# Later loading of the bias table and convolution taps, and a later bias-row product, in the first layer's row loop

A Trainium2 kernel in Tile, reviewed for correctness before it was run.

## The reference

~~~python
import math
import jax, jax.numpy as jnp
from jax import lax
import numpy as np
D_MODEL = 1024
BATCH = 1
SEQ = 256
DEPTH = 2
HEAD_DIM = 64
N_ATT_HEADS = 8
ATT_WIDTH = N_ATT_HEADS * HEAD_DIM
N_CONV_GROUPS = 8
CONV_WIDTH = 512
MIX_WIDTH = ATT_WIDTH + CONV_WIDTH
IN_COLS = 4 * ATT_WIDTH + 4 * CONV_WIDTH
CONV_K = 3
DILATED_CONFIGS = ((128, 1), (512, 4), (2048, 16))
NUM_BUCKETS = 32
MAX_DISTANCE = 1024
Q_BLOCK = 128
EPS = 1e-6
kernel_name = "hymba_dilated_attn_shortconv_encoder"
def rms_norm(x, g):
    xf = x.astype(jnp.float32)
    y = xf * lax.rsqrt(jnp.mean(xf * xf, axis=-1, keepdims=True) + EPS)
    return (y * g.astype(jnp.float32)).astype(x.dtype)
def dilated_offsets(window, dilation):
    half = window // (2 * dilation)
    return jnp.arange(-half, half + 1, dtype=jnp.int32) * dilation
def t5_bucket(rel):
    nb = NUM_BUCKETS // 2
    max_exact = nb // 2
    ret = jnp.where(rel > 0, nb, 0)
    n = jnp.abs(rel)
    nf = jnp.maximum(n, 1).astype(jnp.float32)
    large = max_exact + (jnp.log(nf / max_exact) / math.log(MAX_DISTANCE / max_exact)
                         * (nb - max_exact)).astype(jnp.int32)
    large = jnp.minimum(large, nb - 1)
    return ret + jnp.where(n < max_exact, n, large)
def dilated_attention(q, k, v, rel_bias):
    B, S, H, hd = q.shape
    qf = (q.astype(jnp.float32) * (hd ** -0.5)).transpose(0, 2, 1, 3)
    kf = k.astype(jnp.float32).transpose(0, 2, 1, 3)
    vf = v.astype(jnp.float32).transpose(0, 2, 1, 3)
    offsets = [dilated_offsets(w, d) for (w, d) in DILATED_CONFIGS]
    biases = [rel_bias.astype(jnp.float32)[t5_bucket(o)].T for o in offsets]
    def block(n):
        start = n * Q_BLOCK
        qb = lax.dynamic_slice_in_dim(qf, start, Q_BLOCK, axis=2)
        pos = start + jnp.arange(Q_BLOCK, dtype=jnp.int32)
        lses, outs = [], []
        for off, bias in zip(offsets, biases):
            idx = pos[:, None] + off[None, :]
            valid = (idx >= 0) & (idx < S)
            idx = jnp.clip(idx, 0, S - 1)
            kg = jnp.take(kf, idx, axis=2)
            vg = jnp.take(vf, idx, axis=2)
            s = jnp.einsum('bhqd,bhqmd->bhqm', qb, kg) + bias[None, :, None, :]
            s = jnp.where(valid[None, None], s, -jnp.inf)
            lse = jax.nn.logsumexp(s, axis=-1)
            p = jnp.exp(s - lse[..., None])
            outs.append(jnp.einsum('bhqm,bhqmd->bhqd', p, vg))
            lses.append(lse)
        w = jax.nn.softmax(jnp.stack(lses, axis=0), axis=0)
        return jnp.sum(w[..., None] * jnp.stack(outs, axis=0), axis=0)
    o = lax.map(block, jnp.arange(S // Q_BLOCK, dtype=jnp.int32))
    return o.transpose(1, 0, 3, 2, 4).reshape(B, S, H * hd)
def short_conv(z, w):
    zp = jnp.pad(z, ((0, 0), (1, 1), (0, 0)))
    return zp[:, :-2] * w[0] + zp[:, 1:-1] * w[1] + zp[:, 2:] * w[2]
def setup_inputs(seed: int = 0) -> dict:
    key = jax.random.key(seed)
    ks = jax.random.split(key, 10)
    f32 = jnp.float32
    x = jax.random.normal(ks[0], (BATCH, SEQ, D_MODEL), f32)
    c = jax.random.normal(ks[1], (BATCH, D_MODEL), f32)
    w_ada = jax.random.normal(ks[2], (DEPTH, D_MODEL, 3 * D_MODEL), f32) * (0.5 * D_MODEL ** -0.5)
    b_ada = jax.random.normal(ks[3], (DEPTH, 3 * D_MODEL), f32) * 0.02
    pre_norm_g = 1.0 + 0.05 * jax.random.normal(ks[4], (DEPTH, D_MODEL), f32)
    w_in = jax.random.normal(ks[5], (DEPTH, D_MODEL, IN_COLS), f32) * (D_MODEL ** -0.5)
    conv_w = jax.random.normal(ks[6], (DEPTH, CONV_K, CONV_WIDTH), f32) * (CONV_K ** -0.5)
    rel_bias = jax.random.normal(ks[7], (NUM_BUCKETS, N_ATT_HEADS), f32) * 0.5
    w_out = jax.random.normal(ks[8], (DEPTH, MIX_WIDTH, D_MODEL), f32) * (MIX_WIDTH ** -0.5)
    post_norm_g = 1.0 + 0.05 * jax.random.normal(ks[9], (DEPTH, D_MODEL), f32)
    return {"x": x, "c": c, "w_ada": w_ada, "b_ada": b_ada, "pre_norm_g": pre_norm_g,
            "w_in": w_in, "conv_w": conv_w, "rel_bias": rel_bias, "w_out": w_out,
            "post_norm_g": post_norm_g}
def reference(x, c, w_ada, b_ada, pre_norm_g, w_in, conv_w, rel_bias, w_out, post_norm_g):
    B, S, _ = x.shape
    A, Cw = ATT_WIDTH, CONV_WIDTH
    c_act = jax.nn.silu(c)
    for l in range(DEPTH):
        mod = c_act @ w_ada[l] + b_ada[l]
        shift, scale, gate = jnp.split(mod, 3, axis=-1)
        h = rms_norm(x, pre_norm_g[l]) * (1.0 + scale[:, None, :]) + shift[:, None, :]
        proj = h @ w_in[l]
        q = proj[..., 0:A].reshape(B, S, N_ATT_HEADS, HEAD_DIM)
        k = proj[..., A:2 * A].reshape(B, S, N_ATT_HEADS, HEAD_DIM)
        v = proj[..., 2 * A:3 * A].reshape(B, S, N_ATT_HEADS, HEAD_DIM)
        g_att = proj[..., 3 * A:4 * A]
        o0 = 4 * A
        u = proj[..., o0:o0 + Cw]
        b_gate = proj[..., o0 + Cw:o0 + 2 * Cw]
        c_gate = proj[..., o0 + 2 * Cw:o0 + 3 * Cw]
        g_conv = proj[..., o0 + 3 * Cw:o0 + 4 * Cw]
        att = dilated_attention(q, k, v, rel_bias).astype(h.dtype) * jax.nn.silu(g_att)
        cnv = b_gate * short_conv(c_gate * u, conv_w[l]) * jax.nn.silu(g_conv)
        mix = jnp.concatenate([att, cnv], axis=-1) @ w_out[l]
        x = x + gate[:, None, :] * rms_norm(mix, post_norm_g[l])
    return x
_drawn_inputs = setup_inputs
def setup_inputs(seed=0):
    import zlib
    import numpy as np
    out = dict(_drawn_inputs(seed))
    spreads = {}
    factors = {}
    for name, (base, spread) in spreads.items():
        noise = np.random.default_rng([zlib.crc32(name.encode()), seed]).standard_normal(out[name].shape)
        drawn = base * np.exp(spread * noise) if base else spread * noise
        out[name] = __import__('jax').numpy.asarray(drawn.astype(out[name].dtype))
    for name, factor in factors.items():
        out[name] = (out[name] * factor).astype(out[name].dtype)
    return out
~~~

## The kernel before

This version passed the check below.

~~~python
import math
from contextlib import ExitStack
import numpy as np
import concourse.bass as bass
import concourse.tile as tile
from concourse import mybir
from concourse._compat import with_exitstack
F32 = mybir.dt.float32
F32R = mybir.dt.float32r
AF = mybir.ActivationFunctionType
ALU = mybir.AluOpType
P = 128
S = 256
D = 1024
KC = D // P
DEPTH = 2
HD = 64
NH = 8
AW = NH * HD
CW = 512
IN_COLS = 4 * AW + 4 * CW
EPS = 1e-6
NB = 32
MAXD = 1024
CONFIGS = ((128, 1), (512, 4), (2048, 16))
MASKED = -1e30
NT = S // P
WC = 256
GATE_AT = ((0, 3), (None, 1))
ROWS_AT = (6, 5)
MODS_AT = (1, 2, 4, 5)
HEAD_AT = ((2, 2, 3, 4, 5, 6, 6, 7), (0, 0, 1, 2, 3, 4, 5, 6))
LAST_SPLIT = (2, 0, 1, 3)
LAST_ORDER = "v store q0 k0 q1 k1 g"
OUT_K = (4, 6, 0, 2)
ROW_ORDER = "q0 q1 sums k0 cols k1 g v"
FIRST_ORDER = "qk sums bias cols lead g v"
MANUAL = {mybir.EngineType.PE, mybir.EngineType.Activation, mybir.EngineType.DVE}
LAST = ((0, 512, 1024), (0, 512, 768, 1024))
HEAT = (4, 4, 2, 2)
LEAD = (2, 1, 1, 1, 1, 0, 0, 0)
def bucket_rows():
    rel = np.arange(-(S - 1), S)[::-1]
    nb = NB // 2
    ex = nb // 2
    n = np.abs(rel)
    nf = np.maximum(n, 1).astype(np.float32)
    large = ex + (np.log(nf / np.float32(ex)) / np.float32(math.log(MAXD / ex)) * np.float32(nb - ex)).astype(np.int32)
    large = np.minimum(large, nb - 1)
    b = np.where(rel > 0, nb, 0) + np.where(n < ex, n, large)
    count = np.zeros(rel.shape, np.int64)
    for w, d in CONFIGS:
        count += (n % d == 0) & (n <= (w // (2 * d)) * d)
    rows = np.zeros((NB + 1, 2 * S), np.float32)
    rows[b, np.arange(rel.size)] = 1.0
    rows[NB, : rel.size] = np.where(count > 0, np.log(np.maximum(count, 1)), MASKED)
    return rows
@with_exitstack
def encoder_kernel(ctx, tc, x, c, w_ada, b_ada, pre_g, w_in, conv_w, rel_bias, w_out, post_g, rows, out):
    nc = tc.nc
    const = ctx.enter_context(tc.tile_pool(name="const", bufs=1))
    wp = ctx.enter_context(tc.tile_pool(name="wp", bufs=6))
    act = ctx.enter_context(tc.tile_pool(name="act", bufs=1))
    work = ctx.enter_context(tc.tile_pool(name="work", bufs=2))
    small = ctx.enter_context(tc.tile_pool(name="small", bufs=2))
    pm = ctx.enter_context(tc.tile_pool(name="pm", bufs=5, space=bass.MemoryType.PSUM))
    ps = ctx.enter_context(tc.tile_pool(name="ps", bufs=3, space=bass.MemoryType.PSUM))
    dram = ctx.enter_context(tc.tile_pool(name="dram", bufs=1, space=bass.MemoryType.DRAM))
    warm = const.tile([P, 1], F32, name="warm")
    nc.vector.memset(warm, 0.0)
    nc.scalar.activation(warm, warm, AF.Silu)
    ident = const.tile([P, P], F32, name="ident")
    nc.gpsimd.memset(ident, 1.0)
    nc.gpsimd.affine_select(ident, ident, pattern=[[1, P]], base=0, channel_multiplier=-1,
                            compare_op=ALU.is_equal, fill=0.0)
    neg_half = const.tile([P, 1], F32, name="neg_half")
    nc.gpsimd.memset(neg_half, -0.5)
    x_sb = act.tile([P, NT, D], F32, name="x_sb")
    x_v = x[0].rearrange("(t p) d -> p t d", p=P)
    for t in range(NT):
        nc.sync.dma_start(x_sb[:, t], x_v[:, t])
    vec = [work.tile([n, P], F32, name=f"vec{n}", tag="junk", bufs=3) for n in (8, 88)]
    nc.scalar.dma_start(vec[0], c[0].rearrange("(r p) -> r p", p=P))
    nc.scalar.dma_start(vec[1][0:48], b_ada.rearrange("l (r p) -> (l r) p", p=P))
    nc.gpsimd.dma_start(vec[1][48:64], pre_g.rearrange("l (r p) -> (l r) p", p=P))
    nc.gpsimd.dma_start(vec[1][64:88], conv_w.rearrange("l t (r p) -> (l t r) p", p=P))
    rb = const.tile([NB + 1, NH], F32, name="rb")
    nc.vector.memset(rb[NB:NB + 1], 1.0)
    nc.gpsimd.dma_start(rb[0:NB], rel_bias)
    rw = work.tile([NB + 1, 2 * S], F32, name="rw", tag="junk", bufs=3)
    nc.gpsimd.dma_start(rw, rows)
    pair = const.tile([P, 2], F32, name="pair")
    nc.vector.memset(pair, 0.0)
    for j in range(4):
        nc.vector.memset(pair[32 * j:32 * j + 1, j % 2:j % 2 + 1], 1.0)
    zeros = act.tile([P, WC], F32, name="zeros", tag="z")
    nc.vector.memset(zeros, 0.0)
    ones = const.tile([P, 32], F32, name="ones")
    nc.vector.memset(ones, 1.0)
    vt = const.tile([P, 96], F32, name="vt")
    c_rep = const.tile([P, KC, 32], F32, name="c_rep")
    scale1 = const.tile([P, DEPTH, KC], F32, name="scale1")
    def vectors(v, o):
        n = v.shape[0]
        vt_ps = ps.tile([P, n], F32, name="ps")
        nc.tensor.transpose(vt_ps, v, ident[:n, :n])
        nc.vector.tensor_copy(vt[:, o:o + n], vt_ps)
    u = const.tile([P, NH, 3 * P], F32, name="u")
    def bias_rows():
        t_ps = ps.tile([NH, 2 * S], F32, name="ps")
        nc.tensor.matmul(t_ps, rb, rw, start=True, stop=True)
        return t_ps
    def store_bias(t_ps):
        t_sb = work.tile([NH, 2 * S], F32, name="t_sb", tag="junk", bufs=3)
        nc.scalar.copy(t_sb, t_ps)
        t_dr = dram.tile([NH, 2 * S], F32, name="t_dr")
        nc.gpsimd.dma_start(t_dr, t_sb)
        return t_dr
    def load_bias(t_dr):
        src = t_dr[:]
        nc.sync.dma_start(u, bass.AP(tensor=src.tensor, offset=src.offset, ap=[[1, P], [2 * S, NH], [1, 3 * P]]))
    def split(raw, shape, parts=None):
        hi, lo = parts or [wp.tile(shape, F32R, name=n, bufs=6) for n in ("hi", "lo")]
        nc.scalar.copy(hi, raw)
        nc.vector.tensor_sub(lo, raw, hi.bitcast(F32))
        return hi, lo
    def load_cols(l, c0):
        raw = wp.tile([P, KC, WC], F32, name="raw")
        nc.sync.dma_start(raw, w_in[l].rearrange("(k p) n -> p k n", p=P)[:, :, c0:c0 + WC])
        return [split(raw[:, :, m * P:(m + 1) * P], [P, KC, P]) for m in range(2)]
    def load_behind(l, c0):
        with tc.issue_after(mod_act.ins), tc.issue_after(mod_dve.ins):
            return load_cols(l, c0)
    def load_raw(l, c0):
        raw = wp.tile([P, KC, WC], F32, name="raw")
        nc.sync.dma_start(raw, w_in[l].rearrange("(k p) n -> p k n", p=P)[:, :, c0:c0 + WC])
        return raw
    def split_part(raw, i):
        return split(raw[:, 4 * i:4 * i + 4, :], [P, 4, WC])
    def load_out(l, k0):
        raw = wp.tile([P, 2, D], F32, name="raw")
        nc.sync.dma_start(raw, w_out[l].rearrange("(k p) n -> p k n", p=P)[:, k0:k0 + 2, :])
        return [split(raw[:, i, :], [P, D]) for i in range(2)]
    def load_ada(l, c0, n):
        raw = wp.tile([P, KC, n], F32, name="raw")
        nc.sync.dma_start(raw, w_ada[l].rearrange("(k p) n -> p k n", p=P)[:, :, c0:c0 + n])
        return raw
    def sumsq(src, junk=None):
        if junk is None:
            junk = work.tile(list(src.shape), F32, name="junk", tag="junk", bufs=3)
        ms = small.tile([P, 1], F32, name="ms", bufs=6)
        nc.scalar.activation(junk, src, AF.Square, scale=1.0 / math.sqrt(D), accum_out=ms)
        return ms
    def rstd_of(*halves):
        me = small.tile([P, 1], F32, name="ms_eps", bufs=4)
        nc.gpsimd.tensor_scalar_add(me, halves[0], EPS)
        for part in halves[1:]:
            part_sum = small.tile([P, 1], F32, name="me", bufs=4)
            nc.gpsimd.tensor_add(part_sum, me, part)
            me = part_sum
        r = small.tile([P, 1], F32, name="rstd", bufs=4)
        last_rstd[0] = nc.gpsimd.tensor_tensor(r, me, neg_half, op=ALU.pow)
        return r
    last_rstd = [None]
    def x_rstd(t, tags=None):
        if tags:
            sq = act.tile([P, D], F32, name=f"sq{t}", tag=tags[t])
            sq = [sq[:, 0:512], sq[:, 512:]]
        else:
            sq = [work.tile([P, 512], F32, name="junk", tag="junk", bufs=3) for _ in range(2)]
        m0 = sumsq(x_sb[:, t, 0:512], sq[0])
        m1 = small.tile([P, 1], F32, name="ms", bufs=6)
        nc.vector.tensor_tensor_reduce(sq[1], x_sb[:, t, 512:], x_sb[:, t, 512:], scale=1.0 / D,
                                       scalar=EPS, op0=ALU.mult, op1=ALU.add, accum_out=m1)
        me = small.tile([P, 1], F32, name="me", bufs=4)
        nc.gpsimd.tensor_add(me, m0, m1)
        r = small.tile([P, 1], F32, name="rstd", bufs=4)
        last_rstd[0] = nc.gpsimd.tensor_tensor(r, me, neg_half, op=ALU.pow)
        return r
    def xhat(t, ms):
        r = rstd_of(*ms)
        xh = work.tile([P, D], F32, name="xhat", tag="row", bufs=2)
        nc.vector.tensor_scalar_mul(xh, x_sb[:, t], r)
        return xh
    hT_hi = act.tile([P, KC, S], F32R, name="hT_hi")
    hT_lo = act.tile([P, KC, S], F32R, name="hT_lo")
    mods = {l: (const.tile([P, KC], F32, name=f"A{l}"), const.tile([P, KC], F32, name=f"B{l}")) for l in range(DEPTH)}
    def modulate(l, src, ks, cols, on_dve=False):
        A, B = mods[l]
        h = work.tile([P, ks.stop - ks.start, cols.stop - cols.start], F32, name="h", bufs=2)
        for i, k in enumerate(range(ks.start, ks.stop)):
            to = h[:, i] if not on_dve else hT_hi[:, k, cols]
            on_act = nc.scalar.activation(to, src[:, i], AF.Identity, scale=A[:, k:k + 1], bias=B[:, k:k + 1])
            if on_dve:
                nc.vector.tensor_scalar(h[:, i], src[:, i], A[:, k:k + 1], B[:, k:k + 1], op0=ALU.mult, op1=ALU.add)
        if not on_dve:
            nc.vector.tensor_copy(hT_hi[:, ks, cols], h)
        return on_act, nc.vector.tensor_sub(hT_lo[:, ks, cols], h, hT_hi[:, ks, cols].bitcast(F32))
    def mm3(o, a, b, first, last, **kw):
        ah, al = a
        bh, bl = b
        nc.tensor.matmul(o, ah, bh, start=first, stop=False, **kw)
        nc.tensor.matmul(o, ah, bl, start=False, stop=False, **kw)
        return nc.tensor.matmul(o, al, bh, start=False, stop=last, **kw)
    def proj_T(l, c0, w=None, pool=pm):
        o = pool.tile([P, 2, S], F32, name="pm" if pool is pm else "ps")
        for m, (wh, wl) in enumerate(w or load_cols(l, c0)):
            for k in range(KC):
                mm3(o[:, m, :], (wh[:, k, :], wl[:, k, :]), (hT_hi[:, k], hT_lo[:, k]), k == 0, k == KC - 1)
        return o
    def ada_load(l, k0, n):
        if n > 1:
            return [load_ada(l, base + k0 * P, n * P) for base in (0, D)]
        raw = wp.tile([P, 2, KC, n * P], F32, name="raw")
        for t in range(2):
            nc.sync.dma_start(raw[:, t], w_ada[l].rearrange("(k p) n -> p k n", p=P)[:, :, t * D + k0 * P:t * D + (k0 + n) * P])
        return [raw[:, t] for t in range(2)]
    def set_mods(l, k0, cols):
        n = cols.shape[-1]
        A, B = [m[:, k0:k0 + n] for m in mods[l]]
        if n == 1:
            shift, gain = vt[:, 8 + 24 * l + k0:9 + 24 * l + k0], vt[:, 56 + 8 * l + k0:57 + 8 * l + k0]
            nc.vector.tensor_scalar(A, cols[:, 1], scale1[:, l, k0:k0 + 1], gain, op0=ALU.add, op1=ALU.mult)
            nc.vector.tensor_scalar_add(B, cols[:, 0], shift)
            return
        nc.vector.tensor_add(A, cols[:, 1], scale1[:, l, k0:k0 + n])
        nc.vector.tensor_mul(A, A, vt[:, 56 + 8 * l + k0:56 + 8 * l + k0 + n])
        nc.vector.tensor_add(B, cols[:, 0], vt[:, 8 + 24 * l + k0:8 + 24 * l + k0 + n])
    def vector_sums(raws, pool, tag):
        for kk in range(KC // 2):
            for kh in range(2):
                k = kk + kh * (KC // 2)
                for raw in raws:
                    if kk == 0:
                        nc.vector.tensor_scalar_mul(raw[:, k], raw[:, k], c_rep[:, k, 0:1])
                    else:
                        nc.vector.scalar_tensor_tensor(raw[:, k], raw[:, k], c_rep[:, k, 0:1], raw[:, k - 1],
                                                       op0=ALU.mult, op1=ALU.add)
        g_ps = pool.tile([P, raws[0].shape[-1]], F32, name=tag)
        for kh in range(2):
            for t in range(2):
                j = 2 * kh + t
                nc.tensor.matmul(g_ps[32 * j:32 * j + 32, :], ones, raws[t][:, (kh + 1) * (KC // 2) - 1, :], start=True, stop=True)
        return take_sums(g_ps)
    def add_sums(g_ps, raws, steps):
        for kk in steps:
            for kh in range(2):
                for t in range(2):
                    j = 2 * kh + t
                    nc.tensor.matmul(g_ps[32 * j:32 * j + 32, :], c_rep[:, kk + kh * (KC // 2), :],
                                     raws[t][:, kk + kh * (KC // 2), :], start=kk == 0, stop=kk == KC // 2 - 1)
    def take_sums(g_ps, copy=nc.scalar.copy):
        acc = work.tile(list(g_ps.shape), F32, name="acc", bufs=5)
        copy(acc, g_ps)
        return acc
    def sums(raws, pool, tag, copy=nc.scalar.copy):
        g_ps = pool.tile([P, raws[0].shape[-1]], F32, name=tag)
        add_sums(g_ps, raws, range(KC // 2))
        return take_sums(g_ps, copy)
    def columns(acc, pool, tag):
        n = acc.shape[-1] // P
        col_ps = pool.tile([P, 2, n], F32, name=tag)
        for b in range(n):
            nc.tensor.matmul(col_ps[:, :, b], acc[:, b * P:(b + 1) * P], pair, start=True, stop=True)
        return col_ps
    gg = {}
    def gate_rows(l, accs):
        row_ps = pm.tile([2, 2, WC], F32, name="pm")
        for q in range(2):
            nc.tensor.matmul(row_ps[:, q], pair, accs[q], start=True, stop=True)
        b_row, g_row = [work.tile([2, 2, WC], F32, name=n, tag="junk", bufs=3) for n in ("b_row", "g_row")]
        nc.gpsimd.dma_start(b_row, b_ada[l, 2 * D:3 * D].rearrange("(h q n) -> h q n", h=2, q=2))
        nc.gpsimd.dma_start(g_row, post_g[l].rearrange("(h q n) -> h q n", h=2, q=2))
        nc.vector.tensor_add(b_row, row_ps, b_row)
        nc.vector.tensor_mul(b_row, b_row, g_row)
        r_dr = dram.tile([2, 2, WC], F32, name=f"r_dr{l}")
        nc.gpsimd.dma_start(r_dr, b_row)
        gg[l] = const.tile([P, 2, 512], F32, name="gg")
        src = r_dr[:]
        nc.gpsimd.dma_start(gg[l], bass.AP(tensor=src.tensor, offset=src.offset, ap=[[0, P], [1, D]]))
    def load_gate(l, q):
        return [load_ada(l, 2 * D + (q + 2 * h) * WC, WC) for h in range(2)]
    gate_acc = {}
    own = [slice(0, HD), slice(HD, P)]
    qkv = {}
    def attention_tiles():
        qkv["v"] = act.tile([P, NT, AW], F32, name="v_sb")
        qkv["q"] = [act.tile([P, 4, S], F32R, name=n) for n in ("q_even", "q_odd")]
        qkv["k"] = act.tile([P, 2, 4, S], F32R, name="k_hh", tag="mix_a")
        qkv["k_lo"] = work.tile([P, 4, S], F32R, name="k_lo", tag="row", bufs=2)
        qkv["o"] = act.tile([P, 4, S], F32, name="att")
    def store_values(v_ps):
        nc.scalar.copy(qkv["v"][:, 0], v_ps[0])
        nc.vector.tensor_copy(qkv["v"][:, 1], v_ps[1])
    def split_heads(i, q_ps, k_ps):
        cs = slice(2 * i, 2 * i + 2)
        for o in range(2):
            hi = qkv["q"][o][own[o], cs]
            nc.scalar.mul(hi, q_ps[own[o]], HD ** -0.5)
            nc.vector.scalar_tensor_tensor(qkv["q"][o][own[1 - o], cs], q_ps[own[o]], HD ** -0.5, hi.bitcast(F32),
                                           op0=ALU.mult, op1=ALU.subtract)
        for o in range(2):
            hi = qkv["k"][own[o], o, cs]
            nc.scalar.copy(hi, k_ps[own[o]])
            nc.scalar.copy(qkv["k"][own[1 - o], o, cs], k_ps[own[o]])
            nc.vector.tensor_sub(qkv["k_lo"][own[o], cs], k_ps[own[o]], hi.bitcast(F32))
    for l in range(DEPTH):
        if l == 0:
            xT = act.tile([P, KC, S], F32, name="xT", tag="mix_a")
            def keep_warm(n):
                h_ps = ps.tile([P, WC], F32, name="ps")
                for _ in range(n):
                    nc.tensor.matmul(h_ps, zeros[:, 0:P], zeros, start=True, stop=True)
            def x_group(t, g, copy):
                tp = pm.tile([P, 4, P], F32, name="pm")
                for i in range(4):
                    k = 4 * g + i
                    nc.tensor.transpose(tp[:, i, :], xhs[t][:, k * P:(k + 1) * P], ident)
                copy(xT[:, 4 * g:4 * g + 4, t * P:(t + 1) * P], tp)
            def load_row(k):
                raw = wp.tile([P, 3 * AW + WC], F32, name="raw")
                cuts = (0, 2 * AW, 3 * AW + WC) if k == 0 else (0, 3 * AW + WC)
                for a, b in zip(cuts, cuts[1:]):
                    row_dma[0] = nc.sync.dma_start(raw[:, a:b], w_in[0, k * P:(k + 1) * P, a:b])
                return raw
            row_dma = [None]
            pieces = [(a, a + 512) for a in range(0, 3 * AW, 512)] + [(3 * AW, 3 * AW + WC)]
            shared = {}
            def row_parts(k):
                if k % 2 == 0:
                    shared["v"] = [wp.tile([P, 2, AW], F32R, name=n, bufs=6) for n in ("hi", "lo")]
                if k % 4 == 0:
                    shared["g"] = [wp.tile([P, 4, WC], F32R, name=n, bufs=6) for n in ("hi", "lo")]
                qk = [wp.tile([P, 2 * AW], F32R, name=n, bufs=6) for n in ("hi", "lo")]
                v = [w[:, k % 2] for w in shared["v"]]
                g = [w[:, k % 4] for w in shared["g"]]
                return qk, v, g, [[w[:, 0:AW] for w in qk], [w[:, AW:] for w in qk], v, g]
            with tc.manual_schedule(engines=MANUAL):
                ada_raw = ada_load(0, 0, 1)
                raw = load_row(0)
                keep_warm(HEAT[0])
                rs = [x_rstd(0, ("att", "u_sb"))]
                vectors(vec[0], 0)
                keep_warm(HEAT[1])
                nc.scalar.activation(c_rep, vt[:, 0:KC, None].to_broadcast([P, KC, 32]), AF.Silu)
                rs.append(x_rstd(1, ("att", "u_sb")))
                xhs = [work.tile([P, D], F32, name="xhat", tag="row", bufs=2) for t in range(NT)]
                for t in range(NT):
                    nc.vector.tensor_scalar_mul(xhs[t], x_sb[:, t], rs[t])
                    for g in range(2 - t):
                        x_group(t, g, nc.scalar.copy)
                acc = sums(ada_raw, ps, "ps", nc.vector.tensor_copy)
                vectors(vec[1], 8)
                for i in range(DEPTH):
                    nc.vector.tensor_scalar_add(scale1[:, i], vt[:, 16 + 24 * i:24 + 24 * i], 1.0)
                keep_warm(HEAT[2])
                q_ps = [pm.tile([P, 2, S], F32, name="pm") for _ in range(2)]
                k_ps = [pm.tile([P, 2, S], F32, name="pm") for _ in range(2)]
                v_ps = [pool.tile([P, AW], F32, name=n) for pool, n in ((pm, "pm"), (ps, "ps"))]
                g0_ps = ps.tile([P, 2, S], F32, name="ps")
                next_row = row_parts(0)
                for k in range(KC):
                    (wh, wl), (vh, vl), (gh, gl), to = next_row
                    if k == 0:
                        set_mods(0, 0, columns(acc, ps, "ps"))
                        for (a, b), w in list(zip(pieces, to))[:LEAD[0]]:
                            nc.scalar.copy(w[0], raw[:, a:b])
                        keep_warm(HEAT[3])
                    if k + 1 < KC:
                        ada_raw = ada_load(0, k + 1, 1)
                    mod_act, mod_dve = modulate(0, xT[:, k:k + 1, :], slice(k, k + 1), slice(0, S), on_dve=k == 0)
                    if k == 0:
                        x_group(1, 1, nc.scalar.copy)
                        for (a, b), w in list(zip(pieces, to))[:LEAD[0]]:
                            nc.vector.tensor_sub(w[1], raw[:, a:b], w[0].bitcast(F32))
                    if k == 1:
                        t_dr = store_bias(t_ps)
                    rest = list(zip(pieces, to))[LEAD[k]:]
                    if k == KC - 1:
                        rest = [rest[i] for i in LAST_SPLIT]
                    for (a, b), w in rest:
                        split(raw[:, a:b], None, w)
                    if k + 1 < KC:
                        raw = load_row(k + 1)
                    first, last = k == 0, k == KC - 1
                    parts = {"q0": (q_ps[0], wh, wl, 0), "q1": (q_ps[1], wh, wl, WC), "k0": (k_ps[0], wh, wl, 2 * WC),
                             "k1": (k_ps[1], wh, wl, 3 * WC), "g": (g0_ps, gh, gl, 0)}
                    if last:
                        w_u = load_cols(0, 4 * AW)
                        with tc.issue_after(row_dma[0].ins):
                            load_bias(t_dr)
                        attention_tiles()
                    def lead_split(k):
                        for (a, b), w in list(zip(pieces, next_row[3]))[:LEAD[k]]:
                            split(raw[:, a:b], None, w)
                    for item in (FIRST_ORDER if first else LAST_ORDER if last else ROW_ORDER).split():
                        if item == "qk":
                            for i, (a, b) in enumerate(((wh, hT_hi), (wh, hT_lo), (wl, hT_hi))):
                                for o, c0 in ((q_ps, 0), (k_ps, AW)):
                                    for m in range(4):
                                        cs = slice(c0 + m * P, c0 + (m + 1) * P)
                                        nc.tensor.matmul(o[m // 2][:, m % 2, :], a[:, cs], b[:, k],
                                                         start=i == 0 and m % 2 == 0, stop=False, skip_group_check=True)
                        elif item == "v":
                            for t in range(NT):
                                ts_ = slice(t * P, (t + 1) * P)
                                mm3(v_ps[t], (hT_hi[:, k, ts_], hT_lo[:, k, ts_]), (vh, vl), first, last)
                        elif item in parts:
                            o, ch, cl, c0 = parts[item]
                            for m in range(2):
                                cs = slice(c0 + m * P, c0 + (m + 1) * P)
                                mm3(o[:, m, :], (ch[:, cs], cl[:, cs]), (hT_hi[:, k], hT_lo[:, k]),
                                    first and m == 0, last, skip_group_check=True)
                        elif item == "bias":
                            t_ps = bias_rows()
                        elif item == "store":
                            store_values(v_ps)
                        elif item == "sums":
                            next_row = row_parts(k + 1)
                            acc = sums(ada_raw, ps, "ps", nc.vector.tensor_copy if first else nc.scalar.copy)
                            if not first:
                                lead_split(k + 1)
                        elif item == "lead":
                            lead_split(k + 1)
                        else:
                            set_mods(0, k + 1, columns(acc, ps, "ps"))
                sg0 = act.tile([P, 2, S], F32, name="sg0")
            nc.scalar.copy(sg0, g0_ps)
            nc.scalar.activation(warm, hT_lo[:, KC - 1, 0:1].bitcast(F32), AF.Exp, scale=0.0)
        else:
            w = load_behind(l, 0)
            q_ps = [proj_T(l, i * WC, w if i == 0 else None) for i in range(2)]
            k_ps = [proj_T(l, AW + i * WC) for i in range(2)]
        if l > 0:
            attention_tiles()
            with tc.issue_after(mod_act.ins), tc.issue_after(mod_dve.ins):
                store_values(v_ps)
        for i in range(2):
            split_heads(i, q_ps[i], k_ps[i])
        pT, turned, taken = {}, {}, {}
        def attend(h):
            o, m = h % 2, h // 2
            s_ps = ps.tile([P, NT, S], F32, name="ps")
            for t in range(NT):
                q = qkv["q"][o][:, m, t * P:(t + 1) * P]
                nc.tensor.matmul(s_ps[:, t, :], q, qkv["k"][:, o, m, :], start=True, stop=False)
                nc.tensor.matmul(s_ps[:, t, :], q[own[o]], qkv["k_lo"][own[o], m, :], start=False, stop=True)
            pr_sb = work.tile([P, NT, S], F32, name="prob", bufs=3)
            mx = small.tile([P, NT], F32, name="mx", bufs=4)
            sm = small.tile([P, NT], F32, name="sm", bufs=4)
            for t in range(NT):
                nc.vector.tensor_tensor_reduce(pr_sb[:, t, :], s_ps[:, t, :], u[:, h, t * P:t * P + S][:, ::-1], scale=-1.0,
                                               scalar=3.0e38, op0=ALU.add, op1=ALU.min, accum_out=mx[:, t:t + 1])
            for t in range(NT):
                nc.scalar.activation(pr_sb[:, t, :], pr_sb[:, t, :], AF.Exp, scale=-1.0, bias=mx[:, t:t + 1],
                                     accum_out=sm[:, t:t + 1])
            rc = small.tile([P, NT], F32, name="rc", bufs=4)
            nc.vector.reciprocal(rc, sm)
            for t in range(NT):
                nc.vector.tensor_scalar_mul(pr_sb[:, t, :], pr_sb[:, t, :], rc[:, t:t + 1])
            t_ps = ps.tile([P, NT, S], F32, name="ps")
            for t in range(NT):
                for kt in range(NT):
                    turned[h] = nc.tensor.transpose(t_ps[:, kt, t * P:(t + 1) * P], pr_sb[:, t, kt * P:(kt + 1) * P], ident)
            pT[h] = work.tile([P, NT, S], F32, name="pT", bufs=3)
            (nc.vector.tensor_copy, nc.scalar.copy)[h % 2](pT[h], t_ps)
            if h % 2 == 0:
                return
            a_ps = ps.tile([P, S], F32, name="ps")
            for kt in range(NT):
                for hh in (h - 1, h):
                    taken[h] = nc.tensor.matmul(a_ps[(hh % 2) * HD:(hh % 2 + 1) * HD, :], qkv["v"][:, kt, hh * HD:(hh + 1) * HD],
                                     pT[hh][:, kt, :], start=kt == 0, stop=kt == NT - 1)
            nc.scalar.copy(qkv["o"][:, h // 2], a_ps)
        nxt = l + 1 < DEPTH
        if nxt:
            parts = const.tile([32, P], F32, name="parts")
        def mods_task(s):
            yield
            yield
            acc = (vector_sums if s == 2 else sums)(ada_load(l + 1, 2 * s, 2), pm, "pm")
            nc.gpsimd.dma_start(parts[8 * s:8 * s + 8], acc[0:P:32].rearrange("j (b p) -> j b p", p=P))
            if s < 3:
                return
            yield
            yield
            col_ps = pm.tile([P, 4, 2, 2, 2], F32, name="pm")
            nc.tensor.transpose(col_ps.rearrange("p s h t b -> p (s h t b)"), parts, ident[:32, :32])
            cols = small.tile([P, 2, KC], F32, name="cols", bufs=1)
            half = small.tile([P, 4, 2, 2], F32, name="half", bufs=1)
            nc.vector.tensor_copy(half, col_ps[:, :, 0])
            nc.vector.tensor_add(cols.rearrange("p t (s b) -> p s t b", b=2), col_ps[:, :, 1], half)
            set_mods(l + 1, 0, cols)
        def gate_task(q):
            yield
            yield
            gate_acc.setdefault(l, []).append((vector_sums if q == l else sums)(load_gate(l, q), pm, "pm"))
        def rows_task():
            with tc.issue_after(last_rstd[0].ins):
                gate_rows(l, gate_acc[l])
            yield
        o0 = 4 * AW
        u_sb = act.tile([P, 4, S], F32, name="u_sb")
        z = act.tile([P, 4, S + 2], F32, name="z")
        y = act.tile([P, 4, S], F32, name="y", tag="u_sb")
        nc.vector.memset(z[:, :, 0:1], 0.0)
        nc.vector.memset(z[:, :, S + 1:S + 2], 0.0)
        halves = [slice(0, 2), slice(2, 4)]
        starts = [[] for _ in range(16)]
        heads = [[h for h in range(NH) if HEAD_AT[l][h] == i] for i in range(16)]
        for q, at in enumerate(GATE_AT[l]):
            if at is not None:
                starts[at].append(gate_task(q))
        starts[ROWS_AT[l]].append(rows_task())
        if nxt:
            for q, at in enumerate(MODS_AT):
                starts[at].append(mods_task(q))
        running = []
        step = [0]
        def side():
            for h in heads[step[0]]:
                with tc.high_priority(1000):
                    attend(h)
            running.extend(starts[step[0]])
            step[0] += 1
            for t in list(running):
                try:
                    next(t)
                except StopIteration:
                    running.remove(t)
        def chunk(c0, use, w=None, pool=pm):
            use(proj_T(l, c0, w, pool))
            side()
        for i, hs in enumerate(halves):
            chunk(o0 + i * WC, lambda o: nc.scalar.copy(u_sb[:, hs], o), w_u if l + i == 0 else None, ps if l == 0 and i == 1 else pm)
        for i, hs in enumerate(halves):
            chunk(o0 + 2 * CW + i * WC, lambda o: nc.vector.tensor_mul(z[:, hs, 1:S + 1], o, u_sb[:, hs]))
        for m in range(4):
            wv = [vt[:, 72 + 12 * l + 4 * tap + m:73 + 12 * l + 4 * tap + m] for tap in range(3)]
            nc.scalar.activation(y[:, m], z[:, m, 0:S], AF.Copy, scale=wv[0])
            nc.vector.scalar_tensor_tensor(y[:, m], z[:, m, 1:S + 1], wv[1], y[:, m], op0=ALU.mult, op1=ALU.add)
            nc.vector.scalar_tensor_tensor(y[:, m], z[:, m, 2:S + 2], wv[2], y[:, m], op0=ALU.mult, op1=ALU.add)
        sg = z[:, :, 1:S + 1]
        cnv = act.tile([P, 2, 4, S], F32R, name="mix_a")
        def conv_gates():
            for i, hs in enumerate(halves):
                chunk(o0 + 3 * CW + i * WC, lambda o: nc.scalar.activation(sg[:, hs], o, AF.Silu))
                nc.vector.tensor_mul(y[:, hs], y[:, hs], sg[:, hs])
        def conv_b():
            for i, hs in enumerate(halves):
                chunk(o0 + CW + i * WC, lambda o: nc.vector.tensor_mul(y[:, hs], o, y[:, hs]))
        def conv_split(hs):
            nc.scalar.copy(cnv[:, 0, hs], y[:, hs])
            nc.vector.tensor_sub(cnv[:, 1, hs], y[:, hs], cnv[:, 0, hs].bitcast(F32))
        if l > 0:
            conv_gates()
            conv_b()
        else:
            conv_b()
            conv_gates()
        for hs in halves:
            conv_split(hs)
        sga = act.tile([P, 4, S], F32, name="sga", tag="q_odd")
        for i, hs in enumerate(halves):
            silu = lambda o: nc.scalar.activation(sga[:, hs], o, AF.Silu)
            if l + i == 0:
                silu(sg0)
            else:
                chunk(3 * AW + i * WC, silu)
        for hs in halves:
            nc.vector.tensor_mul(qkv["o"][:, hs], qkv["o"][:, hs], sga[:, hs])
            nc.scalar.copy(hT_hi[:, hs], qkv["o"][:, hs])
            nc.vector.tensor_sub(hT_lo[:, hs], qkv["o"][:, hs], hT_hi[:, hs].bitcast(F32))
        def mix_k(k, ts_):
            if k < 4:
                return hT_hi[:, k, ts_], hT_lo[:, k, ts_]
            return cnv[:, 0, k - 4, ts_], cnv[:, 1, k - 4, ts_]
        cuts = [[slice(0, 512), slice(512, 1024)] for _ in range(NT)]
        if not nxt:
            cuts[1][1:] = [slice(512, 768), slice(768, 1024)]
        o_ps = [[pm.tile([P, cs.stop - cs.start], F32, name="pm") for cs in cuts[t]] for t in range(NT)]
        def out_k(t, w, k, n, first, last):
            cs = cuts[t][n]
            mm3(o_ps[t][n], mix_k(k, slice(t * P, (t + 1) * P)), (w[0][:, cs], w[1][:, cs]), first, last)
        def out_pair(w, k0, ts):
            for kk in range(2):
                for t in ts:
                    for n in range(len(cuts[t])):
                        out_k(t, w[kk], k0 + kk, n, k0 + kk == OUT_K[0], False)
        out_pair(load_out(l, OUT_K[0]), OUT_K[0], range(NT))
        side()
        w1 = load_out(l, OUT_K[1])
        with tc.issue_after(turned[NH - 1].ins):
            out_pair(w1, OUT_K[1], range(1) if nxt else range(NT))
        side()
        w2 = load_out(l, OUT_K[2])
        with tc.issue_after(taken[NH - 1].ins):
            out_pair(w2, OUT_K[2], range(1))
        side()
        while running or any(starts[step[0]:]) or any(heads[step[0]:]):
            side()
        w = load_out(l, OUT_K[3])
        if nxt:
            vw_raw = [load_raw(l + 1, 2 * AW + i * WC) for i in range(2)]
            gw = load_gate(l + 1, 0)
        og = [[work.tile([P, 512], F32, name="og", tag=("prob", "pT")[t], bufs=3) for _ in range(2)] for t in range(NT)]
        mso = [[], []]
        def last_products(t, n):
            for kk in range(2):
                out_k(t, w[kk], OUT_K[3] + kk, n, False, kk == 1)
        def squares(t, n):
            mso[t].append(sumsq(o_ps[t][n]))
        def gated(t, n):
            cs = cuts[t][n]
            half, at = cs.start // 512, slice(cs.start % 512, (cs.stop - 1) % 512 + 1)
            nc.vector.tensor_mul(og[t][half][:, at], o_ps[t][n], gg[l][:, half, at])
        def residual(t, cols=(0, 512, 1024)):
            r = rstd_of(*mso[t])
            for i, (a, b) in enumerate(zip(cols, cols[1:])):
                nc.vector.scalar_tensor_tensor(x_sb[:, t, a:b], og[t][a // 512][:, a % 512:a % 512 + b - a], r,
                                               x_sb[:, t, a:b], op0=ALU.mult, op1=ALU.add)
                if not nxt:
                    (nc.sync, nc.scalar)[i % 2].dma_start(out[0, t * P:(t + 1) * P, a:b], x_sb[:, t, a:b])
        if not nxt:
            for t in range(NT):
                if t > 0:
                    out_pair(w2, OUT_K[2], (t,))
                for n in range(len(cuts[t])):
                    last_products(t, n)
                    squares(t, n)
                    gated(t, n)
                residual(t, LAST[t])
            continue
        def chunks(xh, t, g):
            tp = ps.tile([P, 4, P], F32, name="ps")
            for i in range(4):
                k = 4 * g + i
                nc.tensor.transpose(tp[:, i, :], xh[:, k * P:(k + 1) * P], ident)
            return tp
        def inputs(tp, t, g):
            for i in (0, 2):
                last = modulate(l + 1, tp[:, i:i + 2], slice(4 * g + i, 4 * g + i + 2), slice(t * P, (t + 1) * P))
            return last
        with tc.manual_schedule(engines=MANUAL):
            for n in range(2):
                last_products(0, n)
                squares(0, n)
                gated(0, n)
            residual(0)
            r0 = x_rstd(0)
            out_pair(w1, OUT_K[1], (1,))
            vw = [[split_part(vw_raw[0], 0)]]
            xh0 = work.tile([P, D], F32, name="xhat", tag="row", bufs=2)
            nc.vector.tensor_scalar_mul(xh0, x_sb[:, 0], r0)
            vw[0].append(split_part(vw_raw[0], 1))
            vw.append([[act.tile([P, 4, WC], F32R, name=f"vw_{n}", tag=n) for n in ("q_even", "q_odd")]])
            split(vw_raw[1][:, 0:4], None, vw[1][0])
            out_pair(w2, OUT_K[2], (1,))
            last_products(1, 0)
            squares(1, 0)
            gated(1, 0)
            tps = [chunks(xh0, 0, g) for g in range(2)]
            inputs(tps[0], 0, 0)
            last_products(1, 1)
            squares(1, 1)
            gated(1, 1)
            inputs(tps[1], 0, 1)
            vw[1].append([wp.tile([P, 4, WC], F32R, name=n, bufs=6) for n in ("hi", "lo")])
            nc.scalar.copy(vw[1][1][0], vw_raw[1][:, 4:8])
            residual(1)
            r1 = x_rstd(1)
            xh1 = work.tile([P, D], F32, name="xhat", tag="row", bufs=2)
            nc.vector.tensor_scalar_mul(xh1, x_sb[:, 1], r1)
            nc.vector.tensor_sub(vw[1][1][1], vw_raw[1][:, 4:8], vw[1][1][0].bitcast(F32))
            v_ps = [pm.tile([P, AW], F32, name="pm") for _ in range(NT)]
            def values(t, i, part):
                ts_ = slice(t * P, (t + 1) * P)
                wh, wl = vw[i][part]
                for kk in range(4):
                    k = 4 * part + kk
                    mm3(v_ps[t][:, i * WC:(i + 1) * WC], (hT_hi[:, k, ts_], hT_lo[:, k, ts_]),
                        (wh[:, kk, :], wl[:, kk, :]), k == 0, k == KC - 1)
            g_ps = pm.tile([P, WC], F32, name="pm")
            add_sums(g_ps, gw, range(2))
            for i in range(2):
                values(0, 0, i)
            values(0, 1, 0)
            add_sums(g_ps, gw, range(2, 4))
            gate_acc[l + 1] = [take_sums(g_ps)]
            tps = [chunks(xh1, 1, g) for g in range(2)]
            inputs(tps[0], 1, 0)
            mod_act, mod_dve = inputs(tps[1], 1, 1)
            values(0, 1, 1)
            for i in range(2):
                values(1, i, 0)
                values(1, i, 1)
_INS = ["x", "c", "w_ada", "b_ada", "pre_norm_g", "w_in", "conv_w", "rel_bias", "w_out", "post_norm_g"]
def kernel(**inputs):
    import concourse.bacc as bacc
    from concourse.bass_utils import run_bass_kernel_spmd as run
    nc = bacc.Bacc("TRN2", target_bir_lowering=False, num_devices=1)
    arrays = {f"in_{n}": np.ascontiguousarray(inputs[n]) for n in _INS}
    arrays["offset_rows"] = bucket_rows()
    args = [nc.dram_tensor(n, a.shape, mybir.dt.from_np(a.dtype), kind="ExternalInput").ap() for n, a in arrays.items()]
    args.append(nc.dram_tensor("out_0", (1, S, D), F32, kind="ExternalOutput").ap())
    with tile.TileContext(nc, schedule_with_timeline_sim=True) as tc:
        encoder_kernel(tc, *args)
    r = run(nc, [arrays], core_ids=[0])
    return r.results[0]["out_0"]
~~~

## The change

The start of the kernel competes for DMA time with x, the modulation vectors and the first weight rows, so inputs not needed at once are moved out of it. `rel_bias`, `rows` and `conv_w` are now loaded on the sync queue by `late_loads()` after row 2 has been requested, and `pre_g` joins `b_ada` on the scalar queue. The bias-row product and the transpose of the convolution taps run at trip `BIAS_AT = 3`. The bias rows are copied out one trip later, still well ahead of `load_bias` on the last trip.

~~~diff
--- before.py
+++ after.py
@@ -33,9 +33,11 @@
 LAST_SPLIT = (2, 0, 1, 3)
 LAST_ORDER = "v store q0 k0 q1 k1 g"
 OUT_K = (4, 6, 0, 2)
 ROW_ORDER = "q0 q1 sums k0 cols k1 g v"
-FIRST_ORDER = "qk sums bias cols lead g v"
+FIRST_ORDER = "qk sums cols lead g v"
+BIAS_AT = 3
+LATE_AT = 1
 MANUAL = {mybir.EngineType.PE, mybir.EngineType.Activation, mybir.EngineType.DVE}
 LAST = ((0, 512, 1024), (0, 512, 768, 1024))
 HEAT = (4, 4, 2, 2)
 LEAD = (2, 1, 1, 1, 1, 0, 0, 0)
@@ -78,18 +80,20 @@
     x_sb = act.tile([P, NT, D], F32, name="x_sb")
     x_v = x[0].rearrange("(t p) d -> p t d", p=P)
     for t in range(NT):
         nc.sync.dma_start(x_sb[:, t], x_v[:, t])
-    vec = [work.tile([n, P], F32, name=f"vec{n}", tag="junk", bufs=3) for n in (8, 88)]
+    vec = [work.tile([n, P], F32, name=f"vec{n}", tag="junk", bufs=3) for n in (8, 64)]
     nc.scalar.dma_start(vec[0], c[0].rearrange("(r p) -> r p", p=P))
     nc.scalar.dma_start(vec[1][0:48], b_ada.rearrange("l (r p) -> (l r) p", p=P))
-    nc.gpsimd.dma_start(vec[1][48:64], pre_g.rearrange("l (r p) -> (l r) p", p=P))
-    nc.gpsimd.dma_start(vec[1][64:88], conv_w.rearrange("l t (r p) -> (l t r) p", p=P))
+    nc.scalar.dma_start(vec[1][48:64], pre_g.rearrange("l (r p) -> (l r) p", p=P))
     rb = const.tile([NB + 1, NH], F32, name="rb")
     nc.vector.memset(rb[NB:NB + 1], 1.0)
-    nc.gpsimd.dma_start(rb[0:NB], rel_bias)
     rw = work.tile([NB + 1, 2 * S], F32, name="rw", tag="junk", bufs=3)
-    nc.gpsimd.dma_start(rw, rows)
+    late = work.tile([24, P], F32, name="vec24", tag="junk", bufs=3)
+    def late_loads():
+        nc.sync.dma_start(rb[0:NB], rel_bias)
+        nc.sync.dma_start(rw, rows)
+        nc.sync.dma_start(late, conv_w.rearrange("l t (r p) -> (l t r) p", p=P))
     pair = const.tile([P, 2], F32, name="pair")
     nc.vector.memset(pair, 0.0)
     for j in range(4):
         nc.vector.memset(pair[32 * j:32 * j + 1, j % 2:j % 2 + 1], 1.0)
@@ -372,17 +376,19 @@
                     if k == 0:
                         x_group(1, 1, nc.scalar.copy)
                         for (a, b), w in list(zip(pieces, to))[:LEAD[0]]:
                             nc.vector.tensor_sub(w[1], raw[:, a:b], w[0].bitcast(F32))
-                    if k == 1:
+                    if k == BIAS_AT + 1:
                         t_dr = store_bias(t_ps)
                     rest = list(zip(pieces, to))[LEAD[k]:]
                     if k == KC - 1:
                         rest = [rest[i] for i in LAST_SPLIT]
                     for (a, b), w in rest:
                         split(raw[:, a:b], None, w)
                     if k + 1 < KC:
                         raw = load_row(k + 1)
+                    if k == LATE_AT:
+                        late_loads()
                     first, last = k == 0, k == KC - 1
                     parts = {"q0": (q_ps[0], wh, wl, 0), "q1": (q_ps[1], wh, wl, WC), "k0": (k_ps[0], wh, wl, 2 * WC),
                              "k1": (k_ps[1], wh, wl, 3 * WC), "g": (g0_ps, gh, gl, 0)}
                     if last:
@@ -392,8 +398,11 @@
                         attention_tiles()
                     def lead_split(k):
                         for (a, b), w in list(zip(pieces, next_row[3]))[:LEAD[k]]:
                             split(raw[:, a:b], None, w)
+                    if k == BIAS_AT:
+                        t_ps = bias_rows()
+                        vectors(late, 72)
                     for item in (FIRST_ORDER if first else LAST_ORDER if last else ROW_ORDER).split():
                         if item == "qk":
                             for i, (a, b) in enumerate(((wh, hT_hi), (wh, hT_lo), (wl, hT_hi))):
                                 for o, c0 in ((q_ps, 0), (k_ps, AW)):
@@ -410,10 +419,8 @@
                             for m in range(2):
                                 cs = slice(c0 + m * P, c0 + (m + 1) * P)
                                 mm3(o[:, m, :], (ch[:, cs], cl[:, cs]), (hT_hi[:, k], hT_lo[:, k]),
                                     first and m == 0, last, skip_group_check=True)
-                        elif item == "bias":
-                            t_ps = bias_rows()
                         elif item == "store":
                             store_values(v_ps)
                         elif item == "sums":
                             next_row = row_parts(k + 1)
~~~

## The check

The check is the build for the chip, then a run in the instruction-level simulator with its race detector on. The run must end, and the outputs must be finite and agree with the reference within bounds. The ways it can end:

A. it passes
B. a data race: two accesses to the same memory (SBUF, PSUM or DRAM) that nothing orders, a PSUM bank conflict among them
C. a semaphore race: a wait that different increments can meet, or an increment or clear that is not ordered with a wait and can change what the wait sees
D. deadlock or hang: instructions wait on each other for ever, whether the build finds the cycle, the simulator stops, or the run times out
E. NaN or inf turns up in an output or on the way
F. wrong values: finite, but they differ from the reference by more than the check allows
G. a read of memory that was never written or still holds another tile's data, or an access out of bounds
H. the build refuses the kernel: no space, an operand or instruction that the hardware rules do not allow, or a check of the builder such as low-precision accumulation
I. the chip stops the program with an error

## The review, before the run

**PSUM slots of `ps` at trip 3 (least trusted).** `pm` has 5 buffers and `ps` has 3. Together they fill the 8 banks per partition given in the Trainium skill's "PSUM — Partial Sum Buffer" page, so there is no spare bank.

Inside the row loop, `pm` is fully taken by `q_ps` (2), `k_ps` (2) and `v_ps[0]`. In `ps`, two tiles are long-lived:
- `v_ps[1]` is first written by item `v` of trip 0 and read only by `store_values` on trip 7.
- `g0_ps` is first written by item `g` of trip 0 and read by `nc.scalar.copy(sg0, g0_ps)` after the loop.

From trip 1 on, a single `ps` slot rotates among the `sums` and `columns` tiles.

The old order put `bias` in trip 0 before `g v`, when the long-lived pair had not yet claimed its slots. `store_bias` then ran on trip 1 before that trip's `sums`. The maximum was three live tiles.

The new trip 3 does this:
1. `t_ps = bias_rows()` takes the rotating slot, which trip 2's `columns` tile has released. Its only reader is `nc.scalar.copy(t_sb, t_ps)`, now under `if k == BIAS_AT + 1`, on trip 4.
2. `vectors(late, 72)` then transposes into a new `ps` tile. The live tiles are `v_ps[1]`, `g0_ps` and `t_ps`, so this is a fourth tile over three slots.
3. Without that transpose, the trip's `sums` and `cols` items would each need a slot while `t_ps` is still held.

Reordering could help only if ACT pulled the trip-4 copy forward. The loop runs under `tc.manual_schedule(engines=MANUAL)`, and MANUAL holds PE, Activation and DVE, so these engines should follow code order. The cycle is then:
- The PE transpose of `late` waits for the slot of `t_ps`.
- That slot is freed by the ACT copy of trip 4.
- That copy follows, on ACT, trip 3's `copy(acc, g_ps)`; `take_sums` uses `nc.scalar.copy` because `first` is false.
- `copy(acc, g_ps)` needs trip 3's `add_sums` matmuls.
- Those matmuls follow the transpose on PE.

No other release breaks it: `v_ps[1]` frees on trip 7 and `g0_ps` after the loop. The slot allocator should find this at build time.

**SBUF tag `junk` (3 slots).** The order of first writes is `vec8`, `vec64`, `rw`, `late`, `t_sb`. `vec8` is released by its transpose before the loop, so `late` can take its slot. `vec64` is released by `vectors(vec[1], 8)`, also before the loop, so `t_sb` can take that one. `x_rstd` uses the `att` and `u_sb` tags here. Safe.

**Column layout of `vt`.** `vec[1]` now has 64 rows and fills columns 8 to 71. `late` has 24 rows and fills 72 to 95. The convolution reads `72 + 12*l + 4*tap + m`, at most 95. The earlier readers, `scale1` and `set_mods` among them, stay below 72. Safe.

**`rb` and `rw`.** Row 32 of `rb` is set by memset and rows 0 to 31 by the late DMA. Both loads are issued on trip 1 and read on trip 3, with tracked dependencies. Safe.

**DMA queues.** The late loads are plain fp32 copies with no cast, so the sync queue is legal. For data and slots they wait on nothing later than a pre-loop transpose, so they likely do not block the weight stream.

**`t_dr`.** It is written on trip 4 and read by `load_bias` on trip 7 through an AP over the DRAM tile, as before. The order is unchanged in kind.

**Numerics.** The same products and the same values are computed; nothing changes.

**Names.** `late`, `late_loads` and `t_ps` are all bound before use on the trips that touch them.

Chances: A 6%, B 1%, C 1%, D 87%, E 0.5%, F 1%, G 1%, H 2%, I 0.5%.

Forecast: D.

## The result

The version deadlocked.

~~~text
DeadlockException: Deadlock detected!
Tile z_2503 (needed by I-2505, InstMemset from kernel.py::513) is waiting for a slot of tag 'z' (without tag= or offset=, a tile's tag is its name) of pool 'act' (bufs=1); all of that tag's slots are held by z_893.
Tile ps_492 (needed by I-493, InstMatmult from kernel.py::110) is waiting for a slot of tag 'ps' (without tag= or offset=, a tile's tag is its name) of pool 'ps' (bufs=3); all of that tag's slots are held by ps_213, ps_214, ps_490.
Tile raw_722 (needed by I-723, InstDMACopy from kernel.py::220) is waiting for a slot of tag 'raw' (without tag= or offset=, a tile's tag is its name) of pool 'wp' (bufs=6); all of that tag's slots are held by raw_475, raw_488, raw_562, raw_579, raw_642, raw_657.
If the tiles on a line above must be live at the same time, raise bufs= for their tag or give some of them another tag.
  line 713, in kernel: with tile.TileContext(nc, schedule_with_timeline_sim=True) as tc:
~~~

## The repair

A later version passed the same check. Against the failing version:

~~~diff
--- before.py
+++ after.py
@@ -377,8 +377,6 @@
                         x_group(1, 1, nc.scalar.copy)
                         for (a, b), w in list(zip(pieces, to))[:LEAD[0]]:
                             nc.vector.tensor_sub(w[1], raw[:, a:b], w[0].bitcast(F32))
-                    if k == BIAS_AT + 1:
-                        t_dr = store_bias(t_ps)
                     rest = list(zip(pieces, to))[LEAD[k]:]
                     if k == KC - 1:
                         rest = [rest[i] for i in LAST_SPLIT]
@@ -400,7 +398,7 @@
                         for (a, b), w in list(zip(pieces, next_row[3]))[:LEAD[k]]:
                             split(raw[:, a:b], None, w)
                     if k == BIAS_AT:
-                        t_ps = bias_rows()
+                        t_dr = store_bias(bias_rows())
                         vectors(late, 72)
                     for item in (FIRST_ORDER if first else LAST_ORDER if last else ROW_ORDER).split():
                         if item == "qk":
~~~

## Why

**The slots.** Pool `ps` has 3 buffers. Two are taken on trip 0. Item `g` writes `g0_ps`, which is read only by `nc.scalar.copy(sg0, g0_ps)` after the loop. Item `v` writes `v_ps[1]`, which is read only by `store_values(v_ps)` on trip 7. From trip 1 on, one slot rotates among the tiles of `sums` and `columns`.

**Code order on the failing path.**
1. Trip 3: `t_ps = bias_rows()` writes the rotating slot. This is the holder.
2. Trip 3: `vectors(late, 72)` transposes into a new `ps` tile. This is the waiter.
3. Trip 3, item `sums`: the `add_sums` matmuls on PE, then `copy(acc, g_ps)` on ACT.
4. Trip 4, under `if k == BIAS_AT + 1`: `store_bias(t_ps)`, whose `nc.scalar.copy(t_sb, t_ps)` is the only reader of `t_ps`.

The transpose (2) needs the slot that the copy in (4) frees. In ACT's code order, (4) follows the copy in (3). That copy needs matmuls which follow (2) on PE. The loop lies inside `tc.manual_schedule(engines=MANUAL)`, which names both engines; taken to keep them in code order, it closes the circle.

**The message.** In the changed file, line 110 is `nc.tensor.transpose(vt_ps, v, ident[:n, :n])` inside `vectors`, so the waiter `ps_492` is its output. The names ps_213 and ps_214 have consecutive numbers. That fits `v_ps[1]` and `g0_ps`, which are created back to back. The run raw_488, then ps_490, then I-493 on ps_492 fits trip 3's row load, bias product and transpose.

**The other lines of the message follow from this.** Line 220 is the DMA in `ada_load`. Every trip from trip 0 to trip 6 requests one `ada` tile and one row. If raw_475 and raw_488 are trip 3's pair, the next four held tiles are the pairs of trips 4 and 5, and raw_722 is trip 6's `ada` load. It waits for any of these six slots; the oldest tile, raw_475, is read by the blocked matmuls of trip 3's `sums`. The two tiles named `z` belong to the two layers. Layer 1's memset waits for layer 0's `z`, whose readers never run.

**Why the earlier version passed.** Its bias product came in trip 0 before `g v`, and `store_bias` ran on trip 1 before that trip's items. The peak was three live tiles.

**The repair.** `t_dr = store_bias(bias_rows())` puts the ACT copy between the bias product and the transpose. Beyond the work ahead of it in ACT's order, the copy then needs that product and a `junk` slot, and `vec64` has already been released by its transpose before the loop. The slot frees, the transpose takes it, and the DVE copy into `vt` frees it for `sums`. Deleting the trip-4 call belongs to the same move, since `t_ps` no longer exists there. No other line changed. This cures the cycle: at most three `ps` tiles are live, and the check passed.

`BIAS_AT`, `LATE_AT`, the split of the vector table and the moved DMAs stayed as they were, so none of them alone is the fault.

**Not settled.** Deferring only the transpose was not run. By the same count, `sums` on trip 3 would then find the pool full. Whether the build would succeed without the manual schedule was not run. The time PE loses waiting for the ACT copy is not shown.

## On a chip

The message is raised at `with tile.TileContext(nc, schedule_with_timeline_sim=True) as tc:`, during the build, so nothing shown reaches a chip. The shortage itself is physical: `pm` and `ps` already use 5 + 3 = 8 banks, which is all that the Trainium skill's page "PSUM — Partial Sum Buffer" gives per partition, so raising `bufs` for `ps` alone has no room.

## The review in hindsight

The review forecast D, and the run agreed. The deciding step was the count at trip 3: "The live tiles are `v_ps[1]`, `g0_ps` and `t_ps`, so this is a fourth tile over three slots." It then placed the only reader of `t_ps` on trip 4, behind `copy(acc, g_ps)` on ACT, and placed the matmuls of that copy behind the transpose on PE. It also checked that neither long-lived tile frees in time.

The tool named the transpose in `vectors` as the waiter, as the review did. One small flaw lies in presentation. The third entry under "The new trip 3 does this" is a counterfactual and not an event. Its content holds by count: removing the transpose alone would leave `sums` without a slot.

## What to carry to other kernels

When a product is moved to a later point of a loop, recount the live tiles of its pool at the new point, because long-lived tiles may have claimed slots in between. For the tile that holds the last free slot, find the instruction that reads it last and check that it stands in code before the next first write in that pool. If that reader stands later, on an engine whose order is fixed, look for work on that engine that depends on the waiter. Here, consuming the PSUM result before the next first write kept the peak within the pool; another kernel needs its own recount after such a move.
